# A change to a kernel

A Trainium2 kernel in raw Bass. Each change is traced through the code before it is run; then its result is given, and at the end why.

## The inputs

From the reference program:

~~~python
D_MODEL = 1024
BATCH = 1
SEQ = 1024
DEPTH = 1
CTX_LEN = 256
GRID_W = 64
N_MOD = 6
EPS = 1e-6
GLA_HEADS = 4
GLA_DK = 64
GLA_DV = 128
GLA_LR = 16
GLA_TAU = 16.0
GLA_CHUNK = 64
ML_HEADS = 4
ML_DH = 128
ML_CHUNK = 64
CONV_K = 3
N_GROUPS = 4
EXP_PER_GROUP = 8
N_EXPERTS = N_GROUPS * EXP_PER_GROUP
TOP_K = 2
D_EXPERT = 512
MOE_BLOCK = 128
GLA_QK_W = GLA_HEADS * GLA_DK
GLA_V_W = GLA_HEADS * GLA_DV
ML_W = ML_HEADS * ML_DH
MIX_W = GLA_V_W + ML_W
IN_SPLITS = (GLA_QK_W, GLA_QK_W, GLA_V_W, GLA_V_W, 2 * GLA_LR, 2 * ML_W, ML_W, ML_W, 2 * ML_HEADS, 2 * ML_HEADS)
IN_W = sum(IN_SPLITS)
MIX_WIDTH = 512
N_BRANCH = 4
MLA_HEADS = 8
QK_NOPE = 64
QK_ROPE = 32
V_HEAD = 64
Q_LORA = 384
KV_LORA = 256
ROPE_THETA = 10000.0
Q_BLOCK = 128
POOL_WINDOWS = (2, 4, 8, 16)
POOL_GROUP = MIX_WIDTH // 4
SSD_HEADS = 8
SSD_HEADDIM = 64
SSD_GROUPS = 2
SSD_STATE = 64
SSD_CHUNK = 128
CONV_WIDTH = 4
SSD_XBC = SSD_HEADS * SSD_HEADDIM + 2 * SSD_GROUPS * SSD_STATE
LRU_BLOCKS = 8
def setup_inputs(seed=0):
    out = dict(first_inputs(seed))
    for name, value in second_inputs(seed + 1).items():
        if name != "x":
            out[name + "_2"] = value
    return out
def setup_inputs(seed=0):
    import zlib
    import numpy as np
    out = dict(_drawn_inputs(seed))
    spreads = {}
    factors = {'ml_conv_b': 8.0,
     'ml_i_b': 8.0,
     'ml_norm_g': 3.014,
     'router_group_b': 3.49,
     'router_expert_b': 4.253,
     'q_norm_2': 8.0,
     'kv_norm_2': 8.0,
     'ssd_conv_b_2': 48.168,
     'ssd_d_2': 39.336,
     'lru_conv_b_2': 12.986,
     'lru_b_a_2': 200.0,
     'lru_b_i_2': 64.0,
     'g_ple_2': 200.0,
     'pool_scale_2': 5.961,
     'ssd_dt_bias_2': 64.0,
     'ssd_a_log_2': 8.0,
     'ssd_norm_2': 8.0,
     'lru_w_a_2': 2.925,
     'g_mlp_2': 3.628}
    for name, (base, spread) in spreads.items():
        noise = np.random.default_rng([zlib.crc32(name.encode()), seed]).standard_normal(out[name].shape)
        drawn = base * np.exp(spread * noise) if base else spread * noise
        out[name] = __import__('jax').numpy.asarray(drawn.astype(out[name].dtype))
    for name, factor in factors.items():
        out[name] = (out[name] * factor).astype(out[name].dtype)
    return out
~~~

## The kernel

This version passes the check below. Parts that the changes do not touch are left out, as marked.

~~~python
import math
from contextlib import ExitStack
import numpy as np
import concourse.bass as bass
from concourse import mybir
F32 = mybir.dt.float32
I32 = mybir.dt.int32
F32R = mybir.dt.float32r
U32 = mybir.dt.uint32
ALU = mybir.AluOpType
ACT = mybir.ActivationFunctionType
AX = mybir.AxisListType
P = 128
D = 1024
KD = D // P
SEQ, CTX = 1024, 256
TOT = CTX + SEQ
EPS = 1e-6
CH = 128
NCC, NCX = CTX // CH, SEQ // CH
NCH = NCC + NCX
GRID_W = 64
NEG = -1e30
BANK = 512
NE, NG, EG, DE = 32, 4, 8, 512
SLOT = 128
NBLK = SEQ * 2 // SLOT + NE
class Stage:
    def __init__(self, nc, name):
        self.nc, self.name, self.stack, self.used = nc, name, ExitStack(), []
# ... lines 31 to 37 left out
    def sb(self, name, shape, dt=F32):
        return self.stack.enter_context(self.nc.sbuf_tensor(f"{self.name}_{name}", shape, dt))
    def ps(self, name, shape=(P, BANK)):
        return self.stack.enter_context(self.nc.psum_tensor(f"{self.name}_{name}", list(shape), F32))
    def sem(self, name):
        self.used.append(self.nc.alloc_semaphore(f"{self.name}_{name}"))
        return self.used[-1]
    def sems(self, name, n):
        return [self.sem(f"{name}{i}") for i in range(n)]
class Steps:
    def __init__(self, eng, sem, n=0):
        self.eng, self.sem, self.n = eng, sem, n
    def then(self, ins):
        ins.then_inc(self.sem, 1)
        self.n = self.n + 1
        self.eng.wait_ge(self.sem, self.n)
# ... lines 54 to 60 left out
            def _(sp):
                for dst, src in pairs:
                    sp.dma_start(dst, src).then_inc(loaded, 16)
                sp.wait_ge(loaded, 16 * len(pairs))
# ... lines 65 to 71 left out
        self.raw = [s.sb(f"raw{j}", [P, size]) for j in range(2)]
        self.high = [s.sb(f"high{j}", [P, size], F32R) for j in range(2)]
        self.one, self.filled = s.sb("one", [P, 1]), s.sem("filled")
        self.low = [s.sb(f"low{j}", [P, size], F32R) for j in range(2)]
        self.w_in, self.rounded, self.split, self.used = s.sems("w_in", 2), s.sem("rounded"), s.sems("split", 2), s.sems("used", 2)
    def load(self, sp):
        with sp.Fori(0, self.turns // 2) as i:
            for j in range(2):
                sp.wait_ge(self.split[j], i)
                sp.dma_start(self.raw[j][:], self.w[i * 2 + j]).then_inc(self.w_in[j], 16)
# ... lines 82 to 98 left out
        W = Weights(nc, s, w, kt * P, nt)
        ob = [s.sb(f"o{j}", [P, total]) for j in range(2)] if out_dram is not None else None
        xb = [s.sb(f"x{j}", [P, total]) for j in range(2)] if side_dram is not None else None
        ps = [[s.ps(f"p{j}_{c}") for c in range(nb)] for j in range(2)]
        summed, out_taken, stored, x_in = s.sems("summed", 2), s.sems("taken", 2), s.sems("stored", 2), s.sems("x_in", 2)
        with nc.Block() as block:
            @block.sync
            def _(sp):
                W.load(sp)
            @block.gpsimd
            def _(pool):
                W.halve(pool)
# ... lines 111 to 135 left out
                def _(dve):
                    with dve.Fori(0, nt // 2) as i:
                        take(dve, nc.vector, i)
# ... lines 139 to 155 left out
def norm_channels(nc, name, src, total, dst, gain, shift, ones, width=D):
# ... lines 157 to 159 left out
        sq = [s.sb(f"sq{j}", [P, BANK]) for j in range(2)]
        rs = s.sb("rs", [P, total])
        ps = [s.ps(f"p{c}") for c in range(len(cs))]
        squared, used, summed = s.sem("squared"), s.sem("used"), s.sem("summed")
        meant, rooted, scaled, own = s.sem("meant"), s.sem("rooted"), s.sem("scaled"), s.sem("own")
# ... lines 165 to 204 left out
        sq = [s.sb(f"sq{j}", [P, BANK]) for j in range(2)]
        rs = s.sb("rs", [P, total])
        t, y = [s.sb(f"t{j}", [P, total]) for j in range(2)], [s.sb(f"y{j}", [P, total]) for j in range(2)]
        ps = [s.ps(f"p{c}") for c in range(len(cs))]
        squared, used, inverted = s.sem("squared"), s.sem("used"), s.sem("inverted")
        meant, rooted, scaled, gained, left = s.sem("meant"), s.sem("rooted"), s.sem("scaled"), s.sem("gained"), s.sem("left")
# ... lines 211 to 262 left out
        ps, pt = [s.ps(f"p{j}") for j in range(3)], s.ps("pt")
        c_in, silu, w_in, used, taken = s.sem("c_in"), s.sem("silu"), s.sems("w_in", 3), s.sems("used", 3), s.sems("taken", 3)
        turned, own = s.sem("turned"), s.sem("own")
# ... lines 266 to 275 left out
            def _(act):
                act.wait_ge(c_in, 32)
                nc.scalar.activation(cs[:], c2[:], ACT.Silu).then_inc(silu, 1)
# ... lines 279 to 291 left out
                    mm = nc.tensor.transpose(pt[:, 2 * n:2 * n + 2], rows[:, n * P:(n + 1) * P], C["ident"][0:2, 0:2])
# ... lines 293 to 305 left out
ML_H, ML_D = 4, 128
ORDER = [list(range(NCH)), list(range(NCC - 1, -1, -1)) + list(range(NCH - 1, NCC - 1, -1))]
# ... lines 308 to 313 left out
        own = z.sem("own")
# ... lines 315 to 323 left out
        for name, n, at in (("nc", 1, slice(0, CTX)), ("nx", 0, slice(CTX, TOT))):
# ... lines 325 to 328 left out
        self.nc, self.A, self.R, self.h, self.banks = nc, A, R, (hh, hl), banks
# ... lines 330 to 332 left out
        self.raw, self.high, self.low = ([s.sb(f"{n}{j}", [P, D], dt) for j in range(2)] for n, dt in (("raw", F32), ("high", F32R), ("low", F32R)))
        self.one, self.ob = s.sb("one", [P, 1]), [s.sb(f"ob{j}", [P, BANK]) for j in range(3)]
        self.filled, self.begun, self.taken, self.rounded, self.turned, self.placed = (
            s.sem("z_" + n) for n in ("filled", "begun", "taken", "rounded", "turned", "placed"))
        self.w_in, self.split, self.used, self.stored = s.sems("w_in", 2), s.sems("split", 2), s.sems("used", 2), s.sems("z_stored", 3)
# ... lines 338 to 344 left out
    def load(self, sp, n):
        if n >= 2:
            sp.wait_ge(self.split[n % 2], n // 2)
        sp.dma_start(self.raw[n % 2][:], self.A["w_in_s"][n]).then_inc(self.w_in[n % 2], 16)
# ... lines 349 to 374 left out
        n, a, m, last = self.pieces[i]
# ... lines 376 to 379 left out
    def take(self, act, count, to=None):
        S = self.nc.scalar
# ... lines 382 to 398 left out
    def store(self, sp, n):
        for i, (tile, a, m, last) in enumerate(self.pieces):
            if tile == n:
                sp.wait_ge(self.taken, i + 1)
                sp.dma_start(self.R["z_g"][self.gate_of(n)][:, a - CTX:a - CTX + m], self.ob[self.slot[i]][:, 0:m]).then_inc(self.stored[self.slot[i]], 16)
# ... lines 404 to 406 left out
        n, a, m, last = self.pieces[i]
# ... lines 408 to 416 left out
        n, a, m, last = self.pieces[self.rows[x]]
# ... lines 418 to 424 left out
        self.nc, self.A, self.R, self.w, self.b = nc, A, R, w, b
# ... lines 426 to 428 left out
        self.consts, self.zeroed, self.summed, self.own, self.gated, self.stored = (
            s.sem("c_" + n) for n in ("consts", "zeroed", "summed", "own", "gated", "stored"))
        self.steps = 0
    def load(self, sp):
        for dst, src in ((self.w, "conv_w"), (self.b, "conv_b")):
            sp.dma_start(dst[:], self.A[src]).then_inc(self.consts, 16)
# ... lines 435 to 443 left out
        r0, r1 = (lo - CTX) // GRID_W, (a + m - CTX) // GRID_W
# ... lines 445 to 447 left out
        V, j, rows = self.nc.vector, n % 2, self.ROWS
        st = Steps(dve, self.own, self.steps)
# ... lines 450 to 470 left out
        self.nc, self.A, self.R, self.Z, self.pa, self.pk, self.pst, self.C = nc, A, R, Z, pa, pk, pst, C
# ... lines 472 to 496 left out
    def load(self, sp):
        for dst, src in ((self.up[:], self.A["gla_up_w"]), (self.upb[:], self.A["gla_up_b"])):
            sp.dma_start(dst, src).then_inc(self.got, 16)
        self.conv.load(sp)
# ... lines 501 to 505 left out
        V, st = self.nc.vector, Steps(dve, self.own)
# ... lines 507 to 542 left out
        self.done = st.n
# ... lines 544 to 546 left out
        S, u = self.nc.scalar, self.u
# ... lines 548 to 552 left out
        S, g, u, f = self.nc.scalar, self.g, self.u, self.f
# ... lines 554 to 587 left out
            mm = self.nc.tensor.transpose(pk[:, q * CH:(q + 1) * CH], self.qk[q // 2][:, 2 + q % 2, self.span(n, q // 2)], self.C["ident"][:])
# ... lines 589 to 607 left out
        V = self.nc.vector
        st = Steps(dve, self.own, self.done + 3 * n)
# ... lines 610 to 647 left out
    def over(self, eng):
        eng.wait_ge(self.o_stored, 32 * NCX)
        eng.wait_ge(self.conv.stored, 16 * self.conv.TILES)
        eng.wait_ge(self.stated, NCH + 1)
class Memory:
    def __init__(self, nc, s, q, A, R, Z, banks, C, earlier):
        self.nc, self.A, self.R, self.Z, self.C, self.earlier = nc, A, R, Z, C, earlier
        self.X, self.Q, self.Dn = banks[0::2][0:2], banks[1::2][0:2], banks[4]
        self.banks = [banks[0], banks[1], banks[4]]
# ... lines 657 to 666 left out
        (self.zeroed, self.got, self.exped, self.rows, self.turned, self.own, self.read, self.in_, self.start, self.o_done, self.den_read, self.stepped, self.updated) = (
            s.sem("m_" + n) for n in ("zeroed", "got", "exped", "rows", "turned", "own", "read", "in", "start", "o_done", "den_read", "stepped", "updated"))
        self.rows_up, self.args, self.exps, self.qk_done, self.kt_done, self.q_in, self.weighed, self.kw_done, self.gave, self.arg_own, self.stored = (
            s.sems("m_" + n, 2) for n in ("rows_up", "args", "exps", "qk_done", "kt_done", "q_in", "weighed", "kw_done", "gave", "arg_own", "stored"))
# ... lines 671 to 681 left out
        V, st = self.nc.vector, Steps(dve, self.own)
# ... lines 683 to 714 left out
        S = self.nc.scalar
# ... lines 716 to 721 left out
        S = self.nc.scalar
# ... lines 723 to 731 left out
                mm = self.nc.tensor.transpose(self.banks[b][:, j * 64:(j + 1) * 64], (self.ig, self.t)[a][:, c * CH:(c + 1) * CH], self.C["ident"][0:64, 0:64])
# ... lines 733 to 760 left out
                    mm = self.nc.tensor.transpose(self.X[d][:, h * CH:(h + 1) * CH], self.k[:, h, self.span(n, d)], self.C["ident"][:])
# ... lines 762 to 785 left out
    def scalar(self, act, fills):
        S, Z = self.nc.scalar, self.Z
# ... lines 788 to 801 left out
    def store(self, act, n):
        for d in range(2):
            act.wait_ge(self.gave[d], n - NCC + 1)
            act.dma_start(self.R["om"][d, self.late(n, d), :], self.o[d][:].rearrange("p h e -> p (h e)")).then_inc(self.stored[d], 16)
    def vector(self, dve):
# ... lines 807 to 809 left out
        scale = ML_D ** -0.5
# ... lines 811 to 860 left out
    def over(self, eng):
        for d in range(2):
            eng.wait_ge(self.stored[d], 16 * NCX)
LINEAR_FILLS = [(2, 1)] * 8 + [(1, 1)] * 2
MEMORY_FILLS = [(0, 0, 0)] * 2 + [(1, 0, 0), (1, 1, 0)] * 4
def first_scans(nc, A, R, mod, C):
    with Stage(nc, "zs") as s:
# ... lines 868 to 874 stand in the diff
        with Stage(nc, "ml") as q:
            mem = Memory(nc, s, q, A, R, Z, [pa[:, 0], pa[:, 1], pst[:, 0], pst[:, 1], pk[:]], C, lin)
        turned = [pst[:, 0], pst[:, 1]]
        with nc.Block() as block:
            @block.sync
            def _(sp):
                Z.load(sp, 0)
                Z.load(sp, 1)
                lin.load(sp)
                for n in range(N_Z):
                    if n + 2 < N_Z:
                        Z.load(sp, n + 2)
                    if n == 0:
# ... lines 888 to 895 stand in the diff
                        Z.store(sp, n)
                for j in range(3):
                    sp.wait_ge(Z.stored[j], 16 * sum(Z.slot[i] == j for i in Z.out))
                mem.over(sp)
                sp.wait_ge(C["cleared"], 16)
            @block.gpsimd
            def _(pool):
                nc.gpsimd.memset(blank[:], 0.0).then_inc(C["blanked"], 1)
                Z.halve(pool)
# ... lines 905 to 1003 left out
            def _(pool):
                for k in range(KD):
                    pool.wait_ge(silu, 1 + k // 4)
                    nc.gpsimd.tensor_tensor(gate[:, k], gate[:, k], gn[:, k:k + 1].broadcast_to([P, SEQ]), ALU.mult).then_inc(gained, 1)
# ... lines 1008 to 1027 left out
                def low(c):
                    dve.wait_ge(rounded, c + 1)
                    V.tensor_tensor(mixl[:, :, c * CH:(c + 1) * CH], t[c % 2][:], mixh[:, :, c * CH:(c + 1) * CH].bitcast(F32), ALU.subtract).then_inc(left, 1)
# ... lines 1031 to 1102 left out
            def _(dve):
                dve.wait_ge(got, 32)
                for c in range(NCX):
                    dve.wait_ge(logits, c + 1)
                    nc.vector.tensor_tensor(L[:, c, :], pl[c % 2][:, 0:NG + NE], b[:], ALU.add).then_inc(biased, 1)
# ... lines 1108 to 1131 left out
            def _(sp):
                sp.dma_start(ids[:], A["expert_ids"].broadcast_to([P, NE])).then_inc(got, 16)
                sp.dma_start(bids[:], A["block_ids"].broadcast_to([P, NBLK + 2])).then_inc(got, 16)
                sp.wait_ge(noted, 1)
                sp.dma_start(R["slots"].rearrange("(p a) n -> p (a n)", p=P), zero[:]).then_inc(filled, 16)
# ... lines 1137 to 1211 left out
            def _(act):
                act.wait_ge(own, 3)
                nc.scalar.activation(ohn[:], ohn[:], ACT.Exp).then_inc(exps, 1)
                act.wait_ge(hots, 2)
                nc.scalar.activation(gm[:], gm[:], ACT.Exp).then_inc(exps, 1)
# ... lines 1217 to 1226 left out
def experts(nc, A, R, owner, pairs, C):
    U = 4 * D
    with Stage(nc, "ex") as s:
# ... lines 1230 to 1242 left out
        with nc.Block() as block:
# ... lines 1244 to 1287 left out
            def _(pe):
# ... lines 1289 to 1309 left out
                with pe.Fori(0, n) as i:
                    for j in range(2):
# ... lines 1312 to 1322 left out
                        for x_ in range(2):
                            pe.wait_ge(left, b * 6 + (7 + x_))
                            for k in range(2 * x_, 2 * x_ + 2):
                                for g in range(2):
                                    cut = slice(k * D + g * BANK, k * D + (g + 1) * BANK)
# ... lines 1328 to 1331 left out
            def _(act):
                S = nc.scalar
                def high(u, slot, loads, x_):
# ... lines 1335 to 1379 left out
            def _(dve):
                V = nc.vector
                def low(u, slot, order, x_):
                    dve.wait_ge(rounded, order + 1)
                    V.tensor_tensor(half(wl[u], x_), half(raw[slot], x_), half(wh[u], x_).bitcast(F32), ALU.subtract).then_inc(left, 1)
                def rows_rest(b, j):
                    dve.wait_ge(xh_done, b + 1)
                    V.tensor_tensor(xl[j][:], turn(px[:]), xh[j][:].bitcast(F32), ALU.subtract).then_inc(xl_done, 1)
# ... lines 1388 to 1392 left out
                with dve.Fori(0, n) as i:
                    for j in range(2):
                        b = i * 2 + j
                        rows_rest(b + 1, 1 - j)
                        low("u", 1, b * 6 + 8, 0)
# ... lines 1398 to 1400 left out
                        low("u", 1, b * 6 + 9, 1)
                        dve.wait_ge(hh_done, b + 1)
                        V.tensor_tensor(hl[:], turn(pt[:]), hh[:].bitcast(F32), ALU.subtract).then_inc(hl_done, 1)
                        for x_ in range(2):
# ... lines 1405 to 1450 stand in the diff
        with Stage(nc, "mix") as m:
            mixh, mixl = m.sb("mixh", [P, KD, SEQ], F32R), m.sb("mixl", [P, KD, SEQ], F32R)
            mixer_norm(nc, A, R, mixh, mixl, C)
            gemm(nc, "wo", A["w_out"], KD, KD, lambda k, a, m: (mixh[:, k, a:a + m], mixl[:, k, a:a + m]), SEQ,
# ... lines 1455 to 1461 stand in the diff
                own = q.sem("own")
                load(nc, "l2", [(x[:], R["x1"].rearrange("k p t -> p k t")), (gain[:, 0, :], A["norm2_g"])])
                with nc.Block() as block:
                    @block.vector
                    def _(dve):
                        st = Steps(dve, own)
                        st.then(nc.vector.tensor_scalar(gain[:, 1, :], mod[:, 4 * KD:5 * KD, 0], 1.0, None, ALU.add))
                        st.then(nc.vector.tensor_tensor(gain[:, 0, :], gain[:, 0, :], gain[:, 1, :], ALU.mult))
                norm_channels(nc, "n2", x, SEQ, h, lambda k: gain[:, 0, k:k + 1], lambda k: mod[:, 3 * KD + k, 0:1], C["ones"])
# ... lines 1471 to 1482 stand in the diff
TWO_PI_LO = 2 * math.pi - TWO_PI_HI
ROUND = 1.5 * 2.0 ** 23
U_POOL, U_XBC, U_KR, U_Z, U_CQ, U_CKV = 8, 12, 18, 19, 23, 26
N_U = 28
N_UG = N_U + 4 * KD
SH, SHD, SDN = 8, 64, 64
NCK = SEQ // P
# ... lines 1490 to 1495 stand in the diff
        self.W = Weights(nc, s, A["w_ug"], D, N_UG)
        self.ob = [s.sb(f"ob{j}", [P, SEQ]) for j in range(2)]
        self.begun, self.taken, self.stored = s.sem("begun"), s.sem("u_taken"), s.sems("u_stored", 2)
        self.made = self.moved = 0
    def load(self, sp, n):
        if n < N_UG:
# ... lines 1502 to 1511 stand in the diff
                pe.wait_ge(self.taken, m - len(self.banks) + 1)
            for k in range(KD):
                mm = product3(self.nc, self.banks[m % len(self.banks)][:], self.W.tile(n % 2, k), (self.h[0][:, k, cut], self.h[1][:, k, cut]),
                              k == 0, k == KD - 1)
            mm.then_inc(self.W.used[n % 2] if c else self.begun, 1)
            self.made += 1
    def take(self, act, count=1):
        for m in range(self.moved, min(self.moved + count, self.total)):
            n, c = divmod(m, 2)
            if c:
                act.wait_ge(self.W.used[n % 2], n // 2 + 1)
# ... lines 1523 to 1526 left out
            self.nc.scalar.activation(self.ob[n % 2][:, c * BANK:(c + 1) * BANK], self.banks[m % len(self.banks)][:], ACT.Copy).then_inc(self.taken, 1)
            self.moved += 1
    def store(self, sp, n):
        sp.wait_ge(self.taken, 2 * n + 2)
        dst = self.R["u"][n] if n < N_U else self.R["gates"][n - N_U]
        sp.dma_start(dst, self.ob[n % 2][:]).then_inc(self.stored[n % 2], 16)
    def landed(self, eng, n):
        eng.wait_ge(self.stored[n % 2], (n // 2 + 1) * 16)
class Rope:
    def __init__(self, nc, s, A):
        self.nc, self.A = nc, A
        self.cos, self.sin, self.swap = s.sb("cos", [P, SEQ]), s.sb("sin", [P, SEQ]), s.sb("swap", [P, P])
        self.got, self.angled, self.own, self.done = s.sem("r_got"), s.sem("r_angled"), s.sem("r_own"), s.sem("r_done")
    def room(self, q):
        self.pos, self.inv = q.sb("pos", [P, SEQ], I32), q.sb("inv", [P, 1])
    def load(self, sp):
        sp.dma_start(self.pos[:], self.A["positions"].broadcast_to([P, SEQ])).then_inc(self.got, 16)
        sp.dma_start(self.inv[:], self.A["rope_inv"]).then_inc(self.got, 16)
        sp.dma_start(self.swap[:], self.A["swap"]).then_inc(self.got, 16)
# ... lines 1546 to 1559 left out
    def scalar(self, act):
        act.wait_ge(self.angled, 1)
        self.nc.scalar.activation(self.cos[:], self.cos[:], ACT.Sin).then_inc(self.done, 1)
        self.nc.scalar.activation(self.sin[:], self.sin[:], ACT.Sin).then_inc(self.done, 1)
# ... lines 1564 to 1568 left out
class Recurrence:
    HALVES = 4
    def __init__(self, nc, s, q, A, R, F, banks):
# ... lines 1572 to 1585 left out
    def load(self, sp, n):
# ... lines 1587 to 1663 left out
    def store(self, act, n):
        act.wait_ge(self.done, n + 1)
        act.dma_start(self.R["y"][12 + n], self.g[n][:]).then_inc(self.stored, 16)
    def over(self, eng):
        eng.wait_ge(self.stored, 64)
# ... lines 1669 to 1681 left out
    def load(self, sp, n):
        if U_POOL <= n < U_POOL + 4:
            self.F.landed(sp, n)
            sp.wait_ge(self.u_in, 16 * (n - U_POOL))
            sp.dma_start(self.u[:, n - U_POOL, PAD:], self.R["u"][n]).then_inc(self.u_in, 16)
# ... lines 1687 to 1721 left out
    def over(self, eng):
        for j in range(2):
            eng.wait_ge(self.stored[j], 32)
# ... lines 1725 to 1943 left out
    def over(self, eng):
        eng.wait_ge(self.stored, 16)
class Attention:
    QB = SEQ // P
    SCALE = (NOPE + ROPE) ** -0.5
# ... lines 1949 to 2003 left out
        def ready(h):
            pe.wait_ge(self.rotated, h + 2)
            pe.wait_ge(self.k_done, 2 * h + 2)
# ... lines 2007 to 2130 left out
    def vector(self, dve):
# ... lines 2132 to 2141 left out
        def rotate(x, n):
            dve.wait_ge(self.turned_q, n + 1)
            dve.wait_ge(self.rotated, n)
            for c in range(2):
                ins = V.tensor_tensor(self.t[:, c * BANK:(c + 1) * BANK], ps[2 + c][:], self.rope.sin[:, c * BANK:(c + 1) * BANK], ALU.mult)
# ... lines 2147 to 2155 left out
        def greatest(n):
# ... lines 2157 to 2160 left out
            at = w - P - b // 4 * BANK
# ... lines 2162 to 2173 left out
        for n in range(MH * self.QB):
# ... lines 2175 to 2183 left out
            dve.wait_ge(self.summed, n + 1)
# ... lines 2185 to 2188 left out
            if last and h + 1 < MH:
                rotate(self.q[(h + 1) % 2][:], h + 2)
                key(h + 1)
# ... lines 2192 to 2207 stand in the diff
            att = Attention(nc, s, q, A, R, F, banks, C, rope, (ssd,))
        with nc.Block() as block:
# ... lines 2210 to 2224 stand in the diff
                for n in range(N_UG - 2, N_UG):
                    F.landed(sp, n)
# ... lines 2227 to 2235 stand in the diff
                att.tensor(pe)
# ... lines 2237 to 2242 stand in the diff
                ssd.scalar(act)
                att.scalar(act)
# ... lines 2245 to 2250 stand in the diff
                ssd.vector(dve)
                att.vector(dve)
                dve.wait_ge(F.taken, 2 * N_UG)
def merge(nc, A, R, high, rest):
    with Stage(nc, "me") as s:
        turns = 4 * KD // 2
        W = Weights(nc, s, A["w_branch"], D, turns)
# ... lines 2258 to 2262 left out
        y_in, y_high, y_low, g_in, gated, summed, weighed, added, rounded, left = (
            s.sem("y_in"), s.sem("y_high"), s.sem("y_low"), s.sems("g_in", 4), *(s.sem(n) for n in ("gated", "summed", "weighed", "added", "acc_rounded", "left")))
        total = 4 * KD
        with nc.Block() as block:
# ... lines 2267 to 2269 left out
            def _(sp):
                sp.dma_start(yr[:], y_of(BRANCHES[0])).then_inc(y_in, 16)
                for n in range(total):
                    if n % 2 == 0:
                        i = n // 2
                        if i >= 2:
                            sp.wait_ge(W.split[i % 2], i // 2)
# ... lines 2277 to 2284 left out
            def _(pool):
                W.halve(pool)
            @block.tensor
            def _(pe):
                for n in range(total):
# ... lines 2290 to 2293 left out
                    for c in range(2):
                        cut = slice(c * BANK, (c + 1) * BANK)
# ... lines 2296 to 2304 left out
            def _(act):
                def halve(b):
                    act.wait_ge(y_in, 16 * (b + 1))
                    for k in range(4):
                        nc.scalar.activation(yh[b % 2][:, k], yr[:, k], ACT.Copy).then_inc(y_high, 1)
# ... lines 2310 to 2322 left out
            def _(dve):
                V = nc.vector
                def low(b):
                    for k in range(4):
                        dve.wait_ge(y_high, 4 * b + k + 1)
                        V.tensor_tensor(yl[b % 2][:, k], yr[:, k], yh[b % 2][:, k].bitcast(F32), ALU.subtract).then_inc(y_low, 1)
# ... lines 2329 to 2332 left out
                for n in range(total):
                    b, i, k = n // KD, n // 2, n % KD
                    dve.wait_ge(gated, n + 1)
                    if n % 2 == 0:
                        dve.wait_ge(summed, i + 1)
                    else:
                        dve.wait_ge(W.used[i % 2], i // 2 + 1)
                    if b == 0:
                        V.tensor_tensor(acc[:, k], g[n % 4][:], ps[n % 4][:], ALU.mult).then_inc(weighed, 1)
                    else:
                        dve.wait_ge(weighed, KD)
                        if n > KD:
                            dve.wait_ge(added, n - KD)
                        V.tensor_tensor(t[:], g[n % 4][:], ps[n % 4][:], ALU.mult).then_inc(weighed, 1)
                        dve.wait_ge(weighed, n + 1)
                        V.tensor_tensor(acc[:, k], acc[:, k], t[:], ALU.add).then_inc(added, 1)
                    if k == 6 and b < 3:
                        low(b + 1)
# ... lines 2351 to 2354 left out
                dve.wait_ge(left, KD)
def second_block(nc, A, R, C, out):
    tiles_of = lambda r: r.rearrange("k p t -> p k t")
# ... lines 2358 to 2368 stand in the diff
    NB, NW, NHID = 6, 3, KD + 1
    WO, UP, DOWN, GATE, EMB = range(5)
    def __init__(self, nc, s, A, R, C, out, high, rest, gains):
        self.nc, self.A, self.R, self.C, self.out, self.h, self.gains = nc, A, R, C, out, (high, rest), gains
        self.units = self.order()
        self.rank = [sum(v[0] == u[0] for v in self.units[:i]) for i, u in enumerate(self.units)]
# ... lines 2375 to 2386 left out
        self.w_in, self.x_in = s.sems("w_in", 2), s.sems("x_in", 2)
        (self.p_in, self.p_high, self.p_low, self.rounded, self.split, self.used, self.relu, self.hid_sq, self.hid_high, self.hid_low, self.added, self.gated,
         self.weighed, self.squared, self.gathered, self.sums, self.meant, self.rooted, self.inverted, self.scaled, self.h_high, self.h_low, self.final,
         self.stored) = (s.sem(n) for n in (
# ... lines 2391 to 2426 left out
    def load(self, sp):
        half = lambda c: slice(c * BANK, (c + 1) * BANK)
        tiles_of = lambda r, c: r.rearrange("k p t -> p k t")[:, :, half(c)]
# ... lines 2430 to 2444 left out
    def low(self, pool):
# ... lines 2446 to 2499 left out
        def root(j):
            act.wait_ge(self.meant, j + 1)
            S.activation(self.rs[:], self.rs[:], ACT.Sqrt).then_inc(self.rooted, 1)
# ... lines 2503 to 2539 left out
    def vector(self, dve):
# ... lines 2541 to 2545 left out
        def gather(j, n):
            dve.wait_ge(self.squared, KD * j + n + 1)
            if n >= 2:
                dve.wait_ge(self.gathered, (KD - 1) * j + n - 1)
            V.tensor_tensor(self.acc[:], self.acc[:], self.sq[n % 2][:], ALU.add).then_inc(self.gathered, 1)
# ... lines 2551 to 2574 left out
        def remainder(j, k):
            cut = slice(j % 2 * BANK, (j % 2 + 1) * BANK)
            dve.wait_ge(self.h_high, j * KD + k + 1)
            V.tensor_tensor(self.h[1][:, k, cut], self.y[k % 2][:], self.h[0][:, k, cut].bitcast(F32), ALU.subtract).then_inc(self.h_low, 1)
        for u, (kind, c, q, n) in enumerate(self.units):
            b, at, i = self.banks[u % self.NB], self.x[:, n, c * BANK:(c + 1) * BANK], self.rank[u]
# ... lines 2581 to 2614 left out
def tail(nc, A, R, C, out, high, rest, gains):
    with Stage(nc, "t") as s:
        T = Tail(nc, s, A, R, C, out, high, rest, gains)
        with nc.Block() as block:
            @block.sync
            def _(sp):
                T.load(sp)
            @block.gpsimd
            def _(pool):
                T.low(pool)
            @block.tensor
            def _(pe):
                T.tensor(pe)
            @block.scalar
            def _(act):
                T.scalar(act)
            @block.vector
            def _(dve):
                T.vector(dve)
SCRATCH = dict(z_small=(64, TOT), z_g=(KD, P, SEQ), mqk=(8, P, TOT), og=(2, SEQ, 512), om=(2, SEQ, 512),
               x1=(KD, P, SEQ), h2rows=(SEQ, D), yrows=(NBLK * SLOT, D),
               u=(N_U, P, SEQ), gates=(4 * KD, P, SEQ), y=(16, P, SEQ), xa=(KD, P, SEQ), xb=(KD, P, SEQ))
def program(nc, A, out):
    R = {k: nc.dram_tensor(k, shape, F32, kind="Internal").ap() for k, shape in SCRATCH.items()}
    R["slots"] = nc.dram_tensor("slots", ((NBLK + 1) * SLOT, 16), I32, kind="Internal").ap()
    with Stage(nc, "all") as s:
        C = {k: s.sb(k, shape, dt) for k, shape, dt in (
# ... lines 2642 to 2648 stand in the diff
            def _(dve):
                nc.vector.memset(C["ones"][:], 1.0).then_inc(filled, 1)
                dve.wait_ge(filled, 1)
# ... lines 2652 to 2763 left out
~~~

## The check

Each version is built for the chip and then run in the instruction-level simulator with its race detector on. The run must end, and the outputs must be finite and agree with the reference within bounds. A version can fail by a data race, a semaphore race, a deadlock, NaN or inf, wrong values, a read of memory that it has not written, or a refusal by the build. The simulator fills memory that was never written with NaN and refuses most reads of bytes that still belong to an earlier tile.

## Change 1, to the kernel above

~~~diff
--- before.py
+++ after.py
@@ -868,7 +868,7 @@
         hs = s.sb("hs", [P, 2, KD, TOT], F32R)
         first_norm(nc, A, mod, C["ones"], hs[:, 0], hs[:, 1])
         pa, pk, pst = s.ps("pa", [P, 2, BANK]), s.ps("pk"), s.ps("pst", [P, 2, BANK])
-        blank = s.sb("blank", [P, CTX])
+        blank = s.sb("blank", [P, P])
         Z = Inputs(nc, s, A, R, hs[:, 0], hs[:, 1], [s.ps(f"z{j}") for j in range(3)])
         with Stage(nc, "gl") as q:
             lin = Linear(nc, s, q, A, R, Z, pa, pk, pst, C)
@@ -888,8 +888,8 @@
                         lin.spill(sp)
                     if n == 2:
                         sp.wait_ge(C["blanked"], 1)
-                        sp.dma_start(R["yrows"][NE * SLOT:NBLK * SLOT, :].rearrange("(p b) (x n) -> p (b x) n", p=P, n=CTX),
-                                     blank[:].unsqueeze(1).broadcast_to([P, 4 * (NBLK - NE), CTX])).then_inc(C["cleared"], 16)
+                        sp.dma_start(R["yrows"][NE * SLOT:NBLK * SLOT, :].rearrange("(p b) (x n) -> p (b x) n", p=P, n=P),
+                                     blank[:].unsqueeze(1).broadcast_to([P, KD * (NBLK - NE), P])).then_inc(C["cleared"], 16)
                     if n == Z_MV:
                         mem.gates_load(sp)
                     if Z_G0 <= n < Z_MV or n >= Z_G:
@@ -1405,46 +1405,9 @@
                             low("g", 2, b * 6 + (10 + x_), x_)
                         for x_ in range(2):
                             low("o", 0, b * 6 + (12 + x_), x_)
-def combine(nc, A, R, dest, wt, mod, x, C):
-    with Stage(nc, "cb") as s:
-        r = [[s.sb(f"r{j}{k}", [P, D]) for k in range(2)] for j in range(2)]
-        y = [s.sb(f"y{j}", [P, D]) for j in range(2)]
-        pt = [[s.ps(f"pt{j}{h}") for h in range(2)] for j in range(2)]
-        got, mixed, turned, added, own = s.sems("got", 2), s.sem("mixed"), s.sem("turned"), s.sem("added"), s.sem("own")
-        with nc.Block() as block:
-            @block.gpsimd
-            def _(pool):
-                for c in range(NCX):
-                    if c >= 2:
-                        pool.wait_ge(mixed, c - 1)
-                    for k in range(2):
-                        nc.gpsimd.indirect_dma_start(out=r[c % 2][k][:], out_offset=None, in_=R["yrows"],
-                                                     in_offset=bass.IndirectOffsetOnAxis(ap=dest[:, c, k:k + 1], axis=0)).then_inc(got[c % 2], 16)
-            @block.vector
-            def _(dve):
-                st = Steps(dve, own)
-                for c in range(NCX):
-                    dve.wait_ge(got[c % 2], 32 * (c // 2 + 1))
-                    if c >= 2:
-                        dve.wait_ge(turned, c - 1)
-                    st.then(nc.vector.tensor_scalar(y[c % 2][:], r[c % 2][0][:], wt[:, c, 0:1], None, ALU.mult))
-                    nc.vector.scalar_tensor_tensor(y[c % 2][:], r[c % 2][1][:], wt[:, c, 1:2], y[c % 2][:], ALU.mult, ALU.add).then_inc(mixed, 1)
-                    dve.wait_ge(turned, c + 1)
-                    for k in range(KD):
-                        xs = x[:, k, c * P:(c + 1) * P]
-                        nc.vector.scalar_tensor_tensor(xs, pt[c % 2][k // 4][:, k % 4 * P:(k % 4 + 1) * P], mod[:, 5 * KD + k, 0:1], xs, ALU.mult, ALU.add).then_inc(added, 1)
-            @block.tensor
-            def _(pe):
-                for c in range(NCX):
-                    pe.wait_ge(mixed, c + 1)
-                    if c >= 2:
-                        pe.wait_ge(added, KD * (c - 1))
-                    for k in range(KD):
-                        mm = nc.tensor.transpose(pt[c % 2][k // 4][:, k % 4 * P:(k % 4 + 1) * P], y[c % 2][:, k * P:(k + 1) * P], C["ident"][:])
-                    mm.then_inc(turned, 1)
 def first_block(nc, A, R, C):
     with Stage(nc, "b1") as s:
-        mod = s.sb("mod", [P, 6 * KD, 2])
+        mod = C["mod"]
         C["blanked"], C["cleared"] = s.sem("blanked"), s.sem("cleared")
         modulation(nc, A, C, mod)
         first_scans(nc, A, R, mod, C)
@@ -1455,7 +1418,8 @@
                  add_scaled(nc, lambda n: mod[:, bass.ds(n + 2 * KD, 1), 0]), evac_on="vector",
                  out_dram=R["x1"], side_dram=A["xT"].rearrange("p k t -> k p t"))
         with Stage(nc, "moe") as m:
-            dest, wt, owner, pairs = m.sb("dest", [P, NCX, 2], I32), m.sb("wt", [P, NCX, 2]), m.sb("owner", [P, NBLK + 2], I32), m.sb("pairs", [P, 1], I32)
+            dest, wt = C["dest"], C["wt"]
+            owner, pairs = m.sb("owner", [P, NBLK + 2], I32), m.sb("pairs", [P, 1], I32)
             with Stage(nc, "route") as q:
                 x, h, gain = q.sb("x", [P, KD, SEQ]), q.sb("h", [P, KD, SEQ]), q.sb("gain", [P, 2, KD])
                 L = q.sb("L", [P, NCX, NG + NE])
@@ -1471,12 +1435,6 @@
                 router_logits(nc, A, R, h, L, C)
                 route(nc, A, R, L, dest, wt, owner, pairs, C)
             experts(nc, A, R, owner, pairs, C)
-            with Stage(nc, "fin") as q:
-                x, g = q.sb("x", [P, KD, SEQ]), q.sb("g", [P, KD])
-                load(nc, "lf", [(x[:], R["x1"].rearrange("k p t -> p k t")), (g[:], A["final_g"])])
-                combine(nc, A, R, dest, wt, mod, x, C)
-                norm_channels(nc, "nf", x, SEQ, x, lambda k: g[:, k:k + 1], None, C["ones"])
-                load(nc, "sx", [(R["xa"].rearrange("k p t -> p k t"), x[:])])
 MH, NOPE, ROPE, VH = 8, 64, 32, 64
 QL, KVL = 384, 256
 TWO_PI_HI = 6.28125
@@ -1490,6 +1448,181 @@
 BRANCHES = (3, 1, 2, 0)
 MIXW = 512
 PAD = 16
+class Join:
+    NR = 3
+    def __init__(self, nc, s, q, A, R, C, high, rest, gains, banks):
+        self.nc, self.A, self.R, self.C, self.h, self.gains = nc, A, R, C, (high, rest), gains
+        self.dest, self.wt, self.mod = C["dest"], C["wt"], C["mod"]
+        self.x = q.sb("x", [P, KD, SEQ])
+        self.r = [[q.sb(f"r{j}{k}", [P, D]) for k in range(2)] for j in range(self.NR)]
+        self.y, self.sq = ([q.sb(f"{n}{j}", [P, D]) for j in range(2)] for n in ("y", "sq"))
+        self.hy = [q.sb(f"hy{j}", [P, BANK]) for j in range(4)]
+        self.gf, self.gg, self.w2 = q.sb("gf", [P, KD]), q.sb("gg", [P, KD]), q.sb("w2", [P, KD, 2])
+        self.v, self.v2 = q.sb("v", [P, NCX, 2]), q.sb("v2", [P, NCX, 2])
+        self.pt = [banks[0:2], banks[2:4]]
+        self.ps, self.pr, self.pf = banks[4], banks[5:7], banks[0:2]
+        self.got, self.x_in = s.sems("j_got", self.NR), s.sems("j_x_in", 2)
+        (self.g_in, self.own, self.mixed, self.turned, self.added, self.squared, self.summed, self.meant, self.rooted, self.inverted, self.spread, self.scaled,
+         self.h_high, self.ended, self.stored) = (s.sem("j_" + n) for n in (
+             "g_in", "own", "mixed", "turned", "added", "squared", "summed", "meant", "rooted", "inverted", "spread", "scaled", "h_high", "ended", "stored"))
+        self.h_low = s.sems("j_h_low", 2)
+    def load(self, sp):
+        for c in range(2):
+            cut = slice(c * BANK, (c + 1) * BANK)
+            sp.dma_start(self.x[:, :, cut], self.R["x1"].rearrange("k p t -> p k t")[:, :, cut]).then_inc(self.x_in[c], 16)
+            if c == 0:
+                sp.dma_start(self.gf[:], self.A["final_g"]).then_inc(self.g_in, 16)
+                for n, g in enumerate(("g_mix", "g_mlp", "g_ple", "g_final")):
+                    sp.dma_start(self.gains[:, n, :], self.A[g]).then_inc(self.g_in, 16)
+    def store(self, sp):
+        for k in range(KD):
+            sp.wait_ge(self.ended, k + 1)
+            sp.dma_start(self.R["xa"][k], self.x[:, k, :]).then_inc(self.stored, 16)
+        sp.wait_ge(self.stored, 16 * KD)
+    def gather(self, pool, t):
+        if t >= self.NR:
+            pool.wait_ge(self.mixed, t - self.NR + 1)
+        for k in range(2):
+            self.nc.gpsimd.indirect_dma_start(out=self.r[t % self.NR][k][:], out_offset=None, in_=self.R["yrows"],
+                                              in_offset=bass.IndirectOffsetOnAxis(ap=self.dest[:, t, k:k + 1], axis=0)).then_inc(self.got[t % self.NR], 16)
+    def cut(self, c):
+        return slice(c * BANK, (c + 1) * BANK)
+    def low(self, ns, eng, c, k):
+        eng.wait_ge(self.h_high, c * KD + k + 1)
+        ns.tensor_tensor(self.h[1][:, k, self.cut(c)], self.hy[k % 4][:], self.h[0][:, k, self.cut(c)].bitcast(F32), ALU.subtract).then_inc(self.h_low[c], 1)
+    def gpsimd(self, pool, halve):
+        for t in range(NCX):
+            self.gather(pool, t)
+            if t == self.NR - 1:
+                halve(0)
+                halve(1)
+        for k in range(KD):
+            self.low(self.nc.gpsimd, pool, 0, k)
+    def vector(self, dve):
+        V, st = self.nc.vector, Steps(dve, self.own)
+        at = lambda t: slice(t * P, (t + 1) * P)
+        dve.wait_ge(self.g_in, 80)
+        st.then(V.tensor_tensor(self.gg[:], self.gf[:], self.gains[:, 0, :], ALU.mult))
+        st.then(V.memset(self.w2[:], 1.0))
+        st.then(V.tensor_tensor(self.w2[:, :, 1], self.gf[:], self.gf[:], ALU.mult))
+        def mix(t):
+            r0, r1 = self.r[t % self.NR]
+            dve.wait_ge(self.got[t % self.NR], 32 * (t // self.NR + 1))
+            if t >= 2:
+                dve.wait_ge(self.turned, t - 1)
+            st.then(V.tensor_scalar(self.y[t % 2][:], r0[:], self.wt[:, t, 0:1], None, ALU.mult))
+            V.scalar_tensor_tensor(self.y[t % 2][:], r1[:], self.wt[:, t, 1:2], self.y[t % 2][:], ALU.mult, ALU.add).then_inc(self.mixed, 1)
+        def add(t):
+            if t % 4 == 0:
+                dve.wait_ge(self.x_in[t // 4], 16)
+            dve.wait_ge(self.turned, t + 1)
+            for k in range(KD):
+                xs = self.x[:, k, at(t)]
+                V.scalar_tensor_tensor(xs, self.pt[t % 2][k // 4][:, k % 4 * P:(k % 4 + 1) * P], self.mod[:, 5 * KD + k, 0:1], xs, ALU.mult, ALU.add).then_inc(self.added, 1)
+        def mean(c):
+            v, v2, ts = self.v[:, 4 * c:4 * c + 4], self.v2[:, 4 * c:4 * c + 4], self.ps[:, 8 * c:8 * c + 8].rearrange("p (t s) -> p t s", s=2)
+            dve.wait_ge(self.summed, 4 * c + 4)
+            V.tensor_scalar(v2, ts, 1.0 / D, None, ALU.mult).then_inc(self.meant, 1)
+            dve.wait_ge(self.meant, 3 * c + 1)
+            V.tensor_scalar(v[:, :, 0], v2[:, :, 0], EPS, None, ALU.add).then_inc(self.meant, 1)
+            dve.wait_ge(self.meant, 3 * c + 2)
+            V.scalar_tensor_tensor(v[:, :, 1], v[:, :, 0], EPS, v2[:, :, 1], ALU.mult, ALU.add).then_inc(self.meant, 1)
+            dve.wait_ge(self.rooted, c + 1)
+            V.reciprocal(v2, v).then_inc(self.inverted, 1)
+        def scale(c, k):
+            if c == 0 and k == 0:
+                dve.wait_ge(self.added, KD * 4)
+            if c or k >= 4:
+                dve.wait_ge(self.h_low[c if k >= 4 else 0], k - 3 if k >= 4 else KD)
+            dve.wait_ge(self.spread, 4 * c + 4)
+            V.scalar_tensor_tensor(self.hy[k % 4][:], self.x[:, k, self.cut(c)], self.gg[:, k:k + 1], self.pr[c][:], ALU.mult, ALU.mult).then_inc(self.scaled, 1)
+        mix(0)
+        mix(1)
+        add(0)
+        for t in range(2, NCX):
+            mix(t)
+            add(t - 1)
+            if t == 5:
+                mean(0)
+            if t >= 6:
+                for k in range(4 * (t - 6), 4 * (t - 6) + 4):
+                    scale(0, k)
+        add(NCX - 1)
+        mean(1)
+        for k in range(KD + 1):
+            if k < KD:
+                scale(1, k)
+            if k:
+                self.low(V, dve, 1, k - 1)
+        dve.wait_ge(self.h_low[1], KD)
+        dve.wait_ge(self.spread, 16)
+        for k in range(KD):
+            for c in range(2):
+                x = self.x[:, k, self.cut(c)]
+                ins = V.scalar_tensor_tensor(x, x, self.gf[:, k:k + 1], self.pf[c][:], ALU.mult, ALU.mult)
+            ins.then_inc(self.ended, 1)
+    def scalar(self, act):
+        S = self.nc.scalar
+        def square(t):
+            act.wait_ge(self.added, KD * (t + 1))
+            if t >= 2:
+                act.wait_ge(self.summed, t - 1)
+            S.activation(self.sq[t % 2][:].rearrange("p (k t) -> p k t", t=P), self.x[:, :, t * P:(t + 1) * P], ACT.Square).then_inc(self.squared, 1)
+        def root(c):
+            act.wait_ge(self.meant, 3 * c + 3)
+            S.activation(self.v[:, 4 * c:4 * c + 4], self.v[:, 4 * c:4 * c + 4], ACT.Sqrt).then_inc(self.rooted, 1)
+        def round_(c, k):
+            act.wait_ge(self.scaled, c * KD + k + 1)
+            S.activation(self.h[0][:, k, self.cut(c)], self.hy[k % 4][:], ACT.Copy).then_inc(self.h_high, 1)
+        for t in range(5):
+            square(t)
+        root(0)
+        square(5)
+        for k in range(4):
+            round_(0, k)
+        square(6)
+        for k in range(4, KD):
+            round_(0, k)
+        square(7)
+        root(1)
+        for k in range(KD):
+            round_(1, k)
+    def tensor(self, pe):
+        T, C = self.nc.tensor, self.C
+        def turn(t):
+            pe.wait_ge(self.mixed, t + 1)
+            if t >= 2:
+                pe.wait_ge(self.added, KD * (t - 1))
+            for k in range(KD):
+                mm = T.transpose(self.pt[t % 2][k // 4][:, k % 4 * P:(k % 4 + 1) * P], self.y[t % 2][:, k * P:(k + 1) * P], C["ident"][:])
+            mm.then_inc(self.turned, 1)
+        def sums(t):
+            pe.wait_ge(self.squared, t + 1)
+            if t == 4:
+                pe.wait_ge(self.meant, 1)
+            for k in range(KD):
+                mm = T.matmul(self.ps[:, 2 * t:2 * t + 2], self.sq[t % 2][:, k * P:(k + 1) * P], self.w2[:, k, :], start=k == 0, stop=k == KD - 1)
+            mm.then_inc(self.summed, 1)
+        def spread(out, c, x):
+            for t in range(4 * c, 4 * c + 4):
+                T.matmul(out[:, t % 4 * P:(t % 4 + 1) * P], self.v2[:, t, x:x + 1].broadcast_to([P, P]), C["ident"][:], start=True, stop=True).then_inc(self.spread, 1)
+        turn(0)
+        turn(1)
+        sums(0)
+        for t in range(2, NCX):
+            turn(t)
+            if t == 6:
+                pe.wait_ge(self.inverted, 1)
+                spread(self.pr[0], 0, 1)
+            sums(t - 1)
+        sums(NCX - 1)
+        pe.wait_ge(self.inverted, 2)
+        spread(self.pr[1], 1, 1)
+        pe.wait_ge(self.added, KD * NCX)
+        for c in range(2):
+            spread(self.pf[c], c, 0)
+    def ready(self, pe, c):
+        pe.wait_ge(self.h_low[c], KD)
 class Projection:
     def __init__(self, nc, s, A, R, h, banks):
         self.nc, self.R, self.h, self.total, self.banks = nc, R, h, 2 * N_UG, banks
@@ -1502,10 +1635,23 @@
             if n >= 2:
                 sp.wait_ge(self.W.split[n % 2], n // 2)
             sp.dma_start(self.W.raw[n % 2][:], self.W.w[n]).then_inc(self.W.w_in[n % 2], 16)
+    def fill(self, pool):
+        self.nc.gpsimd.memset(self.W.one[:], 1.0).then_inc(self.W.filled, 1)
+    def halve(self, pool, n):
+        W, g, j = self.W, self.nc.gpsimd, n % 2
+        pool.wait_ge(W.filled, 1)
+        pool.wait_ge(W.w_in[j], 16 * (n // 2 + 1))
+        if n >= 2:
+            pool.wait_ge(W.used[j], n // 2)
+        g.tensor_tensor(W.high[j][:], W.raw[j][:], W.one[:].broadcast_to([P, D]), ALU.mult).then_inc(W.rounded, 1)
+        pool.wait_ge(W.rounded, n + 1)
+        g.tensor_tensor(W.low[j][:], W.raw[j][:], W.high[j][:].bitcast(F32), ALU.subtract).then_inc(W.split[j], 1)
     def multiply(self, pe, count=1):
         for m in range(self.made, min(self.made + count, self.total)):
             n, c = divmod(m, 2)
             cut = slice(c * BANK, (c + 1) * BANK)
+            if n == 0:
+                self.join.ready(pe, c)
             if c == 0:
                 pe.wait_ge(self.W.split[n % 2], n // 2 + 1)
             if m >= len(self.banks):
@@ -2192,16 +2338,17 @@
                 greatest(n + 1)
     def over(self, eng):
         eng.wait_ge(self.stored, 64)
-def mixers(nc, A, R, C, h):
+def mixers(nc, A, R, C, h, gains):
     with Stage(nc, "m") as s:
         banks = [s.ps(f"b{j}") for j in range(8)]
         F, rope = Projection(nc, s, A, R, h, banks[5:8]), Rope(nc, s, A)
+        with Stage(nc, "jn") as q:
+            F.join = join = Join(nc, s, q, A, R, C, *h, gains, banks)
+            rope.room(q)
         with Stage(nc, "lr") as q:
             lru = Recurrence(nc, s, q, A, R, F, banks)
             with Stage(nc, "po") as q2:
                 pool = Pooling(nc, s, q2, A, R, F, banks, lru.room[0:2])
-            with Stage(nc, "ro") as q2:
-                rope.room(q2)
         with Stage(nc, "sd") as q:
             ssd = StateSpace(nc, s, q, A, R, F, banks, C, (lru, pool))
         with Stage(nc, "at") as q:
@@ -2210,15 +2357,20 @@
             @block.sync
             def _(sp):
                 F.load(sp, 0)
+                join.load(sp)
                 F.load(sp, 1)
                 rope.load(sp)
+                F.load(sp, 2)
+                F.load(sp, 3)
+                join.store(sp)
+                sp.wait_ge(rope.done, 2)
                 lru.constants(sp)
                 for n in range(N_UG):
-                    F.load(sp, n + 2)
+                    if n >= 2:
+                        F.load(sp, n + 2)
                     F.store(sp, n)
                     lru.load(sp, n)
                     if n == U_POOL - 1:
-                        sp.wait_ge(rope.done, 2)
                         pool.constants(sp)
                     pool.load(sp, n)
                     ssd.load(sp, n)
@@ -2227,9 +2379,13 @@
                 att.over(sp)
             @block.gpsimd
             def _(pool_):
-                F.W.halve(pool_)
+                F.fill(pool_)
+                join.gpsimd(pool_, lambda n: F.halve(pool_, n))
+                for n in range(2, N_UG):
+                    F.halve(pool_, n)
             @block.tensor
             def _(pe):
+                join.tensor(pe)
                 lru.tensor(pe)
                 pool.tensor(pe)
                 ssd.tensor(pe)
@@ -2237,6 +2393,7 @@
                 F.multiply(pe, N_UG * 2)
             @block.scalar
             def _(act):
+                join.scalar(act)
                 rope.scalar(act)
                 lru.scalar(act)
                 pool.scalar(act)
@@ -2245,6 +2402,7 @@
                 F.take(act, N_UG * 2)
             @block.vector
             def _(dve):
+                join.vector(dve)
                 rope.vector(dve)
                 lru.vector(dve)
                 pool.vector(dve)
@@ -2358,11 +2516,7 @@
     with Stage(nc, "b2") as s:
         gains = s.sb("gains", [P, 4, KD])
         high, rest = s.sb("high", [P, KD, SEQ], F32R), s.sb("rest", [P, KD, SEQ], F32R)
-        with Stage(nc, "in5") as f:
-            x = f.sb("x", [P, KD, SEQ])
-            load(nc, "l5", [(gains[:, n, :], A[g]) for n, g in enumerate(("g_mix", "g_mlp", "g_ple", "g_final"))] + [(x[:], tiles_of(R["xa"]))])
-            norm_split(nc, "n5", x, SEQ, high, rest, lambda k: gains[:, 0, k:k + 1], None, C["ones"])
-        mixers(nc, A, R, C, (high, rest))
+        mixers(nc, A, R, C, (high, rest), gains)
         merge(nc, A, R, high, rest)
         tail(nc, A, R, C, out, high, rest, gains)
 class Tail:
@@ -2642,7 +2796,7 @@
             ("keep", [P, 2, P], I32), ("cut", [P, 2, P], F32), ("cutq", [P, P], F32), ("ident", [P, P], F32),
             ("earlier", [P, P], F32))}
         load(nc, "consts", [(t[:], A[k]) for k, t in C.items()])
-        C["ones"] = s.sb("ones", [P, P])
+        C["ones"], C["mod"], C["dest"], C["wt"] = s.sb("ones", [P, P]), s.sb("mod", [P, 6 * KD, 2]), s.sb("dest", [P, NCX, 2], I32), s.sb("wt", [P, NCX, 2])
         filled = s.sem("filled")
         with nc.Block() as block:
             @block.vector
~~~

### Trace

1. Hunks in order.
- `blank` goes from [P, CTX] to [P, P], and the clearing DMA is re-viewed.
- `combine` is removed; `mod` becomes `C["mod"]`.
- `dest` and `wt` become `C[...]`; stage "fin" is removed.
- Class `Join` is added: x, three pairs of r, y, sq, hy, v, v2, w2; banks 0-3 (pt), 4 (ps), 5-6 (pr), 0-1 (pf); 22 semaphores.
- `Projection` gains `fill`, a per-tile `halve` and a `join.ready` wait.
- `mixers` takes `gains`, builds `Join` in stage "jn" with `rope.room`, and reorders the sync queue.
- Stage "in5" is removed, and three tiles are added to `C`.

2. Clearing DMA. NBLK is 16 + 32 = 48, so 2048 rows are cleared. Per partition b = 16, x = 8, n = 128, so (b x) = 128, and KD * 16 = 128. The memset covers all of `blank`. The shapes agree.

3. Moved tiles. `C["mod"]` is still written by `modulation`, and `dest` and `wt` by `route`, both in earlier blocks. The consts `load` runs over `C.items()` before the new keys enter. x1 is written by the "wo" gemm, and yrows by `experts`, directly after which `combine` used to read it. xa gets a new writer, `join.store`.

4. Space in "jn". high and rest 64 KiB, weights 24, ob 8, rope 8.5, x 32, r 24, y and sq 16, hy 8, pos 4: 188.5 KiB, plus a few KiB of constants. The Trainium skill (SBUF page) gives about 208 KiB usable. In the first scans the 128 bytes of dest and wt are offset by 512 fewer for blank. The later stages of the second block grow by 512 bytes; their totals cannot be formed.

5. Gather. t=0,1,2 have no wait. t=3 waits mixed >= 1, which is mix(0), the last reader of r[0]; t=7 waits mixed >= 5, which is mix(4). Readers wait got[t%3] >= 32*(t//3+1): 32, 64 and 96 for t=0, 3, 6. Can a later gather fill an earlier count? No: gather(t+3) follows `mixed` of t, which already waited for both DMAs.

6. y and pt. mix(t) waits turned >= t-1, so turn(t-2) has read y[t%2]. Its first write is waited through `own` before the second instruction reads it. turn(t) waits added >= 8(t-1), so add(t-2) has left pt[t%2]. add(t) waits turned >= t+1, and x_in at t=0 and t=4. No gap.

7. sq and ps. square(t) waits added >= 8(t+1) and summed >= t-1. sums(t) waits squared >= t+1. Does PE write bank 4 while the Vector engine reads it? mean(0) waits summed >= 4, and sums(4) waits meant >= 1, the increment of the only instruction that reads ps. mean(1) reads after summed = 8, the last write. Each `start` clears bits only, as the Trainium skill (PSUM page) says, and each group is complete before the next opens, so finished columns keep their data.

8. mean. Waits are meant >= 1 and 2 for c=0, 4 and 5 for c=1; root waits 3 and 6. Column 0 is m1+eps and column 1 is eps(m1+eps)+m2. With x' = x·gf/sqrt(m1+eps), the second norm divides by sqrt(m2/(m1+eps)+eps); their product gives x·gf·g/sqrt(m2+eps(m1+eps)). The fused formula is exact. w2 holds 1 and gf², and sums gives [token, 2].

9. spread. lhsT is v2 broadcast to [128,128], rhs is ident, so out[m,n] = v2[n]: the token's value on every partition. Counts are 4, 8 and then 16. pr[0] in bank 5 is written after inverted >= 1, pf in banks 0-1 after added >= 64, so every pt read has finished.

10. hy ring. scale(0,4) waits h_low[0] >= 1, scale(0,7) waits 4, scale(1,0..3) wait 8, scale(1,4) waits h_low[1] >= 1. Does the last hang the Vector queue? low(1,0) is issued at loop k=1, ahead of scale at k=4. It waits h_high >= 9, supplied by round_(1,0) after scaled >= 9. The remainder follows the round, so freeing the slot on h_low covers both readers.

11. Deadlock, middle trips. Vector t=5: mix5, add4, mean(0). It needs summed 4 (sums(3), PE trip 4) and rooted 1, behind square(4), which needs added 40 and summed 3; both are present. t=6: add5 needs turn(5), then scale(0,0) needs spread 4, after turn(6), which needs mixed 7 and added 40. t=7: scale(0,4) needs round_(0,0), after square(5), needing added 48 and summed 4. The remainder is on Pool behind gather(7), which needs mixed 5, and behind halve(0), halve(1), which need only loads. Square(6) follows rounds 0-3, square(7) follows round_(0,7) with scaled 8; summed 8 then lets mean(1) proceed. No cycle.

12. Sync queue. F.load(2) waits split[0] >= 1 from halve(0), F.load(3) split[1] >= 1 from halve(1). join.store waits ended 1..8, and `ended` needs no later projection output. The loop skips loads for n=0,1 and loads n+2 from n=2, so each tile is loaded once. Tile 2's halve waits used[0] >= 1, and PE supplies it after join.tensor. `rounded` is n+1 each time.

13. Projection start. m=0 goes to bank 5 after h_low[0] >= 8, which implies every scale(0,k) has read pr[0]. m=1 goes to bank 6 after h_low[1] >= 8, likewise for pr[1]. The high and rest reads of either half therefore follow their writes.

14. Final scaling. x is rewritten after spread >= 16; h_low[1] >= 8 is also waited. The increment sits on c=1 only, with c=0 earlier on the same strict FIFO Vector queue. The store waits ended k+1.

15. Reuse of "jn" memory by "lr". `join.store` waits stored >= 128 and rope.done >= 2 before lru.constants, so x, pos and inv are finished; the other Join buffers are read before `ended`. A Vector memset at the head of `lru.vector`, or an early PE write to banks 0-1 in `lru.tensor`, would matter, but those lines are left out. The recurrence's inputs arrive by DMA after these waits.

16. Semaphores and operands. g_in 80 is five DMAs. h_low[0] comes only from Pool, h_low[1] only from Vector. Every Vector instruction has at most one PSUM input; Pool touches SBUF only.

17. Forecast: a pass. The riskiest new access is reuse of "jn" memory and banks 0-1 by the recurrence; the printed closing lines are `sp.wait_ge(self.stored, 16 * KD)` and `sp.wait_ge(rope.done, 2)`. Residual doubt is an unseen early write there, and space in later stages.

Verdict before the run: it passes the check (chance of passing: 80 in 100).

### Result

The version failed with a data race.

~~~text
RaceCondition: Single-core race (core 0)
WRITE(lr_x0) without proper synchronization with prior op READ(jn_x) that updates m_j_stored to 16, but this WRITE only waited on m_j_stored >= 0 since its last clear or decrement (16 increments before that are not counted). The prior op is SDMA packets on HWDGE queue of SP (qSPDynamicHW) engines 0,1,2,3,4,5,6,7,8,9,10,11,12,13,14,15 (#252 on engine 0).
Prior Instruction I-8099 :  SP DMACopy wait:S[m_j_ended]>=1 out=[dt.float32@xa_set:[[1024, 128], [1, 1024]]] in=[dt.float32@jn_x_set:[[8192, 128], [1, 1024]]] queue=qSPDynamicHW mode=Copy oob_is_err=True cce_op=AluOpType.bypass single_packet=False ant_dge_precooked=True  update:S[m_j_stored]+=16
Current Instruction I-15029 : DVE Memset out=[dt.float32@lr_x0_set:[[1040, 128], [1, 16]]] mode=Const constant=0  update:S[m_l_own]++1
~~~

## Trying a fix

Step 15 named this possibility. Vector's I-15029 memsets `lr_x0`; SP's I-8099 still reads `jn_x` for `xa` after `m_j_ended` >= 1. Only SP waits for `stored`. Vector needs all 128 counts before `rope.vector`, whose `angled` increment also orders the Scalar queue.

~~~diff
--- before.py
+++ after.py
@@ -2404,4 +2404,5 @@
             def _(dve):
                 join.vector(dve)
+                dve.wait_ge(join.stored, 16 * KD)
                 rope.vector(dve)
                 lru.vector(dve)
~~~

Eight stores add 16 each, so 128 means every read of `jn_x` has ended before Vector moves on. They need only `ended` and the `split` counts of the first two tiles, so the wait closes no cycle; `rope.done` is awaited afterwards. No space is added. The remaining risk is a left-out early write by the Tensor queue to banks 0-1, or another fault in later stages that this race hid. Chance of passing: 82 in 100.

The patched version passed the check.

The run confirms that the Vector wait removes the race; on a chip the patched version was not run. For I-15029 the patch adds more order than needed. "Vector needs all 128 counts before `rope.vector`" is false: for I-15029 they are needed only before `lru.vector(dve)`. The earlier place gives up the overlap of `rope.vector` with the stores. That `rope.vector` makes the `angled` increment, and that the Scalar queue needs this order, rest on left-out lines.

## Why change 1 failed

The Trainium skill (architecture and DMA pages) gives the rule: engines run apart unless a semaphore orders them, and a DMA's data is settled only at its full count. A chip can be harmed, since a late store could send zeros to `xa`; whether the timing allows it is not run. The old kernel made `x` in the separate stages "fin" and "in5", whose blocks ended before `mixers` began.

The trace in hindsight. Step 15 went wrong. It concluded "so x, pos and inv are finished" from waits made in the SP queue. It named "A Vector memset at the head of `lru.vector`" as something that would matter, but left it as residual doubt without checking whether the Vector queue waits for the stores. An SP wait holds back SP and whatever depends on its later work, nothing else.

The printed code showed the gap. `Join.vector`, printed in full, has no wait on `self.stored`, and the block itself has no wait between `join.vector(dve)` and `lru.vector(dve)`. The body of `rope.vector` is left out, but `Rope(nc, s, A)` is not given `join`. Later stages receive their predecessors, as in `StateSpace(nc, s, q, A, R, F, banks, C, (lru, pool))` and in `Attention` with `(ssd,)`, and each of those predecessors has an `over(eng)`. In the failing version `Join` has none, and `Recurrence(nc, s, q, A, R, F, banks)` receives no predecessor.

Step 17 leans on the same error by offering two SP waits as the closing lines.

To carry over. When a change puts a new stage's buffers under memory that a later stage reuses within one block, check for each engine that writes there or queue whose DMAs write there, that the write is ordered after every last use of the old buffers, DMA reads included. A wait on SP does not hold Vector unless Vector waits for something that SP does after it.
